# A change to a kernel

A Trainium2 kernel in raw Bass. Each change is traced through the code before it is run; then its result is given, and at the end why.

## The inputs

From the reference program:

~~~python
D_MODEL = 1024
BATCH = 1
SEQ = 256
DEPTH = 1
CHUNK = 64
EPS = 1e-6
ATTN_HEAD_DIM = 64
ATTN_WIDTH = D_MODEL // 2
ATTN_HEADS = ATTN_WIDTH // ATTN_HEAD_DIM
LEFT_CHUNKS = 8
BAND = (LEFT_CHUNKS + 1) * CHUNK
REL_CLIP = 128
N_REL = 2 * REL_CLIP + 1
DN_HEAD_DIM = 128
DN_WIDTH = D_MODEL - ATTN_WIDTH
DN_HEADS = DN_WIDTH // DN_HEAD_DIM
CONV_WIDTH = 4
MIX_WIDTH = ATTN_WIDTH + DN_WIDTH
IN_PROJ_WIDTH = 3 * ATTN_WIDTH + 4 * DN_WIDTH + 2 * DN_HEADS
PEER_HEADS = 8
PEER_KEY_DIM = 256
PEER_HALF = PEER_KEY_DIM // 2
N_KEYS = 128
N_EXPERTS = N_KEYS * N_KEYS
PEER_TOPK = 16
PEER_BLOCK = 128
HG_HEADS = 8
HG_DK = 128
HG_DV = 128
HG_KEY_WIDTH = HG_HEADS * HG_DK
HG_WIDTH = HG_HEADS * HG_DV
SB_HEADS = 16
SB_DH = 64
SB_WIDTH = SB_HEADS * SB_DH
SB_BLOCK = 128
FF_HIDDEN = (8 * D_MODEL + 3 * 256 - 1) // (3 * 256) * 256
IN_SPLITS = (HG_KEY_WIDTH, HG_KEY_WIDTH, HG_WIDTH, HG_WIDTH, SB_WIDTH, SB_WIDTH, SB_WIDTH, D_MODEL, D_MODEL)
IN_WIDTH = sum(IN_SPLITS)
def setup_inputs(seed=0):
    out = dict(first_inputs(seed))
    for name, value in second_inputs(seed + 1).items():
        if name != "x":
            out[name + "_2"] = value
    return out
def setup_inputs(seed=0):
    import zlib
    import numpy as np
    out = dict(_drawn_inputs(seed))
    spreads = {}
    factors = {'norm1_gain': 5.356,
     'attn_q_gain': 8.0,
     'attn_k_gain': 8.0,
     'attn_out_gain': 23.629,
     'dn_a_log': 3.118,
     'dn_out_gain': 7.685,
     'norm2_gain': 10.959,
     'peer_query_gain': 13.057,
     'norm1_gain_2': 3.928,
     'hg_out_norm_2': 107.8,
     'sb_q_norm_2': 40.235,
     'sb_k_norm_2': 36.854,
     'norm2_gain_2': 14.806}
    for name, (base, spread) in spreads.items():
        noise = np.random.default_rng([zlib.crc32(name.encode()), seed]).standard_normal(out[name].shape)
        drawn = base * np.exp(spread * noise) if base else spread * noise
        out[name] = jnp.asarray(drawn.astype(out[name].dtype))
    for name, factor in factors.items():
        out[name] = (out[name] * factor).astype(out[name].dtype)
    return out
~~~

## The kernel

This version passes the check below. Parts that the changes do not touch are left out, as marked.

~~~python
from contextlib import ExitStack
import concourse.bass as bass
from concourse import mybir
F32 = mybir.dt.float32
F32R = mybir.dt.float32r
U32 = mybir.dt.uint32
ALU = mybir.AluOpType
ACT = mybir.ActivationFunctionType
AX = mybir.AxisListType.X
P = 128
D = 1024
KT = D // P
S = 256
# ... lines 14 to 16 left out
SLOTS = 4
SLOT = 2048
UNIT = 512
UPC = SLOT // UNIT
BUFFERS = 4
# ... lines 22 to 28 left out
O_RING = O_W_LO + BUFFERS * UNIT
O_R = O_RING + SLOTS * SLOT
O_PICKS = O_R + P * S
# ... lines 32 to 34 left out
class Stream:
# ... lines 36 to 38 left out
    def add(self, count, source, cols, turned=False):
# ... lines 40 to 61 left out
    def issue(self, sp, upto):
        for seg in self.segments:
            start, count = seg[0], seg[1]
            lo, hi = max(self.issued, start), min(upto, start + count)
            if lo >= hi:
                continue
# ... lines 68 to 81 left out
    def __init__(self, eng, sem, done=0):
        self.eng, self.sem, self.done = eng, sem, done
# ... lines 84 to 95 left out
def build(nc, A, out):
    with ExitStack() as ctx:
        lead = ctx.enter_context(nc.sbuf_tensor("lead", [P, O_R], F32))
        mem = ctx.enter_context(nc.sbuf_tensor("mem", [P, WORDS - O_R], F32))
        mem_base = nc.sbuf_base - 4 * WORDS
        ps = ctx.enter_context(nc.psum_tensor("ps", [P, 8, 512], F32))
        psf = ps[:, :, :].rearrange("p b n -> p (b n)")
# ... lines 103 to 111 left out
        def sem(name):
            stage_sems.append(nc.alloc_semaphore(name))
            return stage_sems[-1]
# ... lines 115 to 118 left out
        def at(off, *shape):
            n = 1
            for s in shape:
                n *= s
            v = lead[:, off:off + n] if off < O_R else mem[:, off - O_R:off - O_R + n]
            if len(shape) == 2:
                v = v.rearrange("p (a b) -> p a b", b=shape[1])
            elif len(shape) == 3:
                v = v.rearrange("p (a b c) -> p a b c", b=shape[1], c=shape[2])
            return v
# ... lines 129 to 146 left out
        def atr(off, *shape):
# ... lines 148 to 151 left out
            else:
                o, tensor = off, nc.alloc_sbuf_tensor_at(f"parts{len(views)}", [P, n], F32R, offset=mem_base + 4 * off)
# ... lines 154 to 161 left out
        unit_used, mod_used = lasting_sem("unit_used"), lasting_sem("mod_tile_used")
# ... lines 163 to 203 left out
        def split_hi(act, n, g, u, rounds):
            if u == 0:
                act.wait_ge(landed[n % SLOTS], rounds * 16 + st.landed_value(n))
            act.wait_ge(unit_used, rounds * (UPC * SLOTS) + (g + 1))
            act.copy(w_hi[g % BUFFERS], st.words(n, u * UNIT, UNIT)).then_inc(hi_ready, 1)
# ... lines 209 to 219 left out
        def sum_and_cross(pe, bank, w, k, start, stop):
            pe.matmul(bank[:, 0:S], w[1], x_hi[:, k, :], start=start, stop=False, skip_group_check=True)
            return pe.matmul(bank.rearrange("p (a t) -> p a t", a=2), w[0], x_both[:, :, k, :], start=False, stop=stop,
                             skip_group_check=True)
        def product_group(pe, c, g, rounds, kind, left, norm=None):
            for k in range(KT):
# ... lines 226 to 228 left out
                parts = [w[(g + k) % BUFFERS] for w in (w_hi, w_lo)]
                if kind == "t":
                    for tt in range(TT):
                        ts = slice(tt * P, (tt + 1) * P)
                        mm = three(pe, ps[:, c % 2 * 4 + tt, :], [a[:, k, ts] for a in left], parts,
                                   k == 0, k == KT - 1)
                else:
                    for m in range(4):
                        ms = slice(m * P, (m + 1) * P)
                        mm = sum_and_cross(pe, ps[:, c % 2 * 4 + m, :], [w[:, ms] for w in parts], k, k == 0, k == KT - 1)
                mm.then_inc(unit_used, 1)
        def split_groups(eng, split, at_unit, seg, groups, evacuate, beside=None, done=0, last=True):
            n0, g0 = seg
            for c in range(groups):
                for u in range(KT):
                    if c or u >= done:
                        split(eng, n0 + 2 * c + u // UPC, g0 + KT * c + u, u % UPC, 0)
                    if u == at_unit and c:
                        eng.wait_ge(unit_used, used_value(g0 + KT * c - 1))
# ... lines 248 to 250 left out
            if last:
                eng.wait_ge(unit_used, used_value(g0 + KT * groups - 1))
# ... lines 253 to 273 left out
        def used_value(g):
            return g + 1 + BUFFERS
# ... lines 276 to 282 left out
        def turn_rows(pe, rows, s_t, b0=0):
            for q in range(4):
                transposes(pe, [(psf[:, b0 * 512 + (k * TT + tt) * P:b0 * 512 + (k * TT + tt + 1) * P],
                                 rows[:, tt, k * P:(k + 1) * P])
                                for k in (2 * q, 2 * q + 1) for tt in range(TT)]).then_inc(s_t, 1)
        def turned_hi(act, s_t, s_hi, b0=0, o_hi=O_X_HI):
            for q in range(4):
                act.wait_ge(s_t, b0 + q + 1)
                act.copy(atr(o_hi, KT * S)[:, q * 512:(q + 1) * 512], ps[:, b0 + q, :]).then_inc(s_hi, 1)
# ... lines 292 to 296 left out
        x = at(O_R, TT, D)
        O_MODS = O_R + TT * D
# ... lines 299 to 301 left out
        c_wide = at(O_R + P * S + 776 + 3 * D, KT, P // 2)
# ... lines 303 to 317 left out
        O_FILL = O_R + P * S + 776
# ... lines 319 to 324 left out
        late_tiles = [at(O_R + (4 + i) * D, D) for i in range(KT)]
# ... lines 326 to 328 left out
        gate_turned = at(O_R + 4 * D, P)[0:KT]
# ... lines 330 to 416 left out
        class FirstNorm(Norm):
# ... lines 418 to 421 left out
            def turn_out(self, act):
                for q in range(4):
                    act.wait_ge(self.s_t, q + 1)
                    act.copy(self.turned[:, 2 * q:2 * q + 2, :].rearrange("p k t -> p (k t)"), ps[:, self.bank0 + q, :])\
# ... lines 426 to 431 left out
            def parts(self, act, k):
# ... lines 433 to 442 left out
        class Turn:
# ... lines 444 to 454 left out
            def hi(self, act, q):
                act.wait_ge(self.s_t, q + 1)
                act.copy(self.pair(x_hi, q), ps[:, 4 + q, :]).then_inc(self.s_hi, 1)
# ... lines 458 to 479 left out
        (s_par, s_ext, s_ext_out, s_bias, s_sq, s_sum, s_std, s_inv) = (sem("att_" + n) for n in (
# ... lines 481 to 493 left out
        with nc.Block() as block:
            n0, g0 = n_in
# ... lines 496 to 534 left out
            def _(pe):
                pe.sem_inc(unit_used, BUFFERS)
# ... lines 537 to 545 left out
                def unit(c, g, k):
                    await_unit(pe, g, 0)
                    parts = [w[g % BUFFERS] for w in (w_hi, w_lo)]
                    b0 = 2 * (c % WIDE)
                    if c >= 3:
                        for tt in range(TT):
                            mm = three(pe, ps[:, b0 + tt, :], [a[:, k, tt * P:(tt + 1) * P] for a in (x_hi, x_lo)], parts,
                                       k == 0, k == KT - 1)
                    else:
                        for m in range(4):
                            mm = three(pe, ps[:, b0 + m // 2, m % 2 * S:(m % 2 + 1) * S],
                                       [w[:, m * P:(m + 1) * P] for w in parts], [a[:, k, :] for a in (x_hi, x_lo)],
                                       k == 0 and m % 2 == 0, k == KT - 1)
                    mm.then_inc(unit_used, 1)
# ... lines 560 to 566 left out
                for c in range(WIDE, 7):
                    pe.wait_ge(s_bank_v, 1)
                    pe.wait_ge(s_bank_a, 2 * (c - WIDE) + 1)
                    for k in range(KT):
                        unit(c, g0 + KT * (c - WIDE) + k, k)
# ... lines 572 to 596 left out
            def _(dve):
# ... lines 598 to 629 left out
                def squares_sum(tt, first):
                    dve.wait_ge(s_sq, tt + 1 + first // 4)
                    dve.tensor_reduce(tiny[:, 16 * tt + first:16 * tt + first + HA], squares[:, tt, first * DA:(first + HA) * DA]
                                      .rearrange("p (h d) -> p h d", d=DA), AX, ALU.add).then_inc(s_sum, 1)
# ... lines 634 to 642 left out
                for s in range(3 * KT):
                    split_lo(dve, n0 + s // UPC, g0 + s, s % UPC, 0)
                    if s == 0:
                        dve.wait_ge(unit_used, used_value(n_wide[KT - 1][1]))
# ... lines 647 to 670 left out
                dve.wait_ge(unit_used, used_value(g0 + KT * 3 - 1))
# ... lines 672 to 675 left out
            def _(act):
# ... lines 677 to 690 left out
                for k in range(KT):
                    norm1.columns(act, k)
                    norm1.parts(act, k)
# ... lines 694 to 696 left out
                act.copy(ba_hi, w_ba).then_inc(s_bah, 1)
                def empty(b, c):
                    act.copy(*out_of(b, c)).then_inc(s_bank_a, 1)
# ... lines 700 to 712 left out
                def root(first):
                    act.wait_ge(s_sum, 2 + first // 4)
                    act.activation(by_head(32, first), by_head(0, first), ACT.Sqrt, bias=eps, scale=1.0 / DA)\
                        .then_inc(s_std, 1)
                for s in range(3 * KT):
                    split_hi(act, n0 + s // UPC, g0 + s, s % UPC, 0)
                    if s == 0:
                        act.wait_ge(unit_used, used_value(n_wide[KT - 1][1]))
# ... lines 721 to 723 left out
                    elif s in (3, 4):
                        act.wait_ge(unit_used, used_value(n_wide[KT - 1][1] + 1))
# ... lines 726 to 728 left out
                    elif s in (7, 8):
                        act.wait_ge(unit_used, used_value(n_wide[KT - 1][1] + 2))
                        empty(s - 7, 2)
                    elif s in (9, 10):
                        act.wait_ge(unit_used, used_value(n_wide[KT - 1][1] + 3))
                        empty(s - 9, 3)
                    elif s == 11:
                        act.wait_ge(unit_used, used_value(g0 + KT - 1))
# ... lines 737 to 748 left out
                    elif s == 19:
                        act.wait_ge(unit_used, used_value(g0 + 2 * KT - 1))
# ... lines 751 to 756 left out
                act.wait_ge(unit_used, used_value(g0 + KT * 3 - 1))
# ... lines 758 to 801 left out
        with nc.Block() as block:
# ... lines 803 to 874 left out
            def _(act):
# ... lines 876 to 902 left out
                for i in range(2):
                    act.wait_ge(s_ssum, i + 1)
                    act.activation(qk_roots[:, i, :], psf[:, 2560:3584], ACT.Ln, bias=eps).then_inc(s_ln, 1)
# ... lines 906 to 910 left out
                act.copy(gcB, psf[:, 2560:3584].rearrange("p (u t) -> p u t", t=P))
            @block.tensor
            def _(pe):
# ... lines 914 to 922 left out
                def products(half):
                    def product(n, second):
                        hd = 4 * half + n
                        rows = slice(hd % 2 * DA, hd % 2 * DA + DA)
                        m = hd // 4 * 4 + hd // 2 % 2
                        q, k = qkT[rows, m, :], qkT[rows, m + 2, :]
                        if second:
                            return pe.matmul(places(hd)[1], q[:, P:S], k, start=False, stop=True, skip_group_check=True)
                        return pe.matmul(places(hd)[0], q[:, 0:P], k[:, 0:P], start=False, stop=True, skip_group_check=True)
                    product(0, False)
                    product(2, False).then_inc(s_even, 1)
                    for n in (0, 2, 1, 3):
                        product(n, True)
                    pe.wait_ge(s_even, half + 1)
                    product(1, False)
                    product(3, False).then_inc(s_sc, 1)
# ... lines 939 to 950 left out
                products(0)
# ... lines 952 to 955 left out
                products(1)
# ... lines 957 to 981 left out
                for u in range(U):
                    mm = pe.matmul(psf[:, 2560 + u * P:2560 + (u + 1) * P], g_wide[:, u, :], upper, start=True, stop=True)
# ... lines 984 to 987 left out
        T, TI = (at(O_C + 2 * 1024 + i * 512, U, HP) for i in range(2))
# ... lines 989 to 1004 left out
        with nc.Block() as block:
# ... lines 1006 to 1022 left out
            def _(act):
# ... lines 1024 to 1031 left out
                kt = psf[:, 2048:3072].rearrange("p (u t) -> p u t", t=P)
# ... lines 1033 to 1038 left out
            def _(dve):
# ... lines 1040 to 1053 left out
                gram = psf[:, 0:1024].rearrange("p (u t) -> p u t", t=P)
# ... lines 1055 to 1061 left out
                dve.tensor_tensor(AT, psf[:, 1024:2048].rearrange("p (u t) -> p u t", t=P), DT, ALU.mult).then_inc(s_L, 1)
            @block.tensor
            def _(pe):
                for b in range(2):
                    for u in range(U):
                        c, hd = divmod(u, HD)
                        q, k = conv[:, hd, c * P:(c + 1) * P], conv[:, 4 + hd, c * P:(c + 1) * P]
                        mm = pe.matmul(psf[:, b * 1024 + u * P:b * 1024 + (u + 1) * P], k, (k, q)[b], start=True, stop=True)
                    mm.then_inc(s_kk, 1)
                    if b == 0:
                        transposes(pe, [(psf[:, 2048 + u * P:2048 + (u + 1) * P],
# ... lines 1073 to 1086 left out
        with nc.Block() as block:
# ... lines 1088 to 1109 left out
            def _(pe):
# ... lines 1111 to 1120 left out
                for i in range(1, 6):
# ... lines 1122 to 1133 left out
                    if i == 1:
                        pe.wait_ge(s_silu, 3)
                        transposes(pe, [(psf[:, 3072 + u * P:3072 + (u + 1) * P],
# ... lines 1137 to 1148 left out
                for u in range(U):
                    mm = pe.matmul(psf[:, u * P:(u + 1) * P], TI_all[:, u, :], vb[:, u, :], start=True, stop=True)
# ... lines 1151 to 1181 left out
            def _(act):
                act.activation(conv[:, 8:12, :], conv[:, 8:12, :], ACT.Silu).then_inc(s_silu, 1)
                act.copy(gate_row, ps[:, 7, :]).then_inc(s_silu, 1)
                for i in range(1, 6):
                    for a in range(2):
# ... lines 1187 to 1189 left out
                        act.copy(XC[:, 4 * a:4 * a + 4, :], ps[:, a, 0:256].rearrange("p (u t) -> p u t", t=HP)).then_inc(s_xe, 1)
# ... lines 1191 to 1196 left out
                    else:
                        act.wait_ge(s_vt, 1)
                        for u in (2 * i - 4, 2 * i - 3):
                            one = act.activation(vb[:, u, :], psf[:, 3072 + u * P:3072 + (u + 1) * P], ACT.Identity,
# ... lines 1201 to 1203 left out
                act.copy(XL[0:HP, :, :], ps[0:HP, 0, :].rearrange("p (u t) -> p u t", t=HP)).then_inc(s_xe, 1)
                for rows, cols in ends:
                    act.copy(TI_all[rows, :, cols], TI[rows, :, :]).then_inc(s_diag, 1)
                act.wait_ge(s_w, 1)
                act.copy(wT, ps[:, 2, :].rearrange("p (u t) -> p u t", t=P)).then_inc(s_wT, 1)
                act.wait_ge(s_st, 1)
                act.copy(state, ps[:, 3, :].rearrange("p (u t) -> p u t", t=P)).then_inc(s_ste, 1)
# ... lines 1211 to 1221 left out
                for h in range(2):
                    act.copy(gate1[:, h * 512:(h + 1) * 512], ps[:, h, :])
# ... lines 1224 to 1268 left out
        def rows_stage(tag, seg, chunks, upto, left, dve_part, turn=None, act_after=None, first=None, last=None, beside=None, busy_after=0):
            s_steps, s_rows = sem(f"{tag}_steps"), sem(f"{tag}_rows_done")
            units = UPC * chunks
            n0, g0 = seg
            with nc.Block() as block:
# ... lines 1274 to 1279 left out
                def _(pe):
                    def half(i, tt):
                        k, c = divmod(i, 2)
                        return three(pe, ps[:, 2 * tt + c, :], [a[:, k, tt * P:(tt + 1) * P] for a in left],
                                     [w[(g0 + i) % BUFFERS] for w in (w_hi, w_lo)], k == 0, k == units // 2 - 1)
                    if turn:
                        turn.turn(pe)
                    for i in range(units - 4):
                        if turn and i % 2 == 0:
                            turn.await_k(pe, i // 2)
                        await_unit(pe, g0 + i, 0)
# ... lines 1291 to 1293 left out
                        half(i, 1).then_inc(unit_used, 1)
                    for i in range(units - 4, units):
                        if turn and i % 2 == 0:
                            turn.await_k(pe, i // 2)
                        await_unit(pe, g0 + i, 0)
                        mm = half(i, 0)
                    mm.then_inc(s_rows, 1)
                    for i in range(units - 4, units):
                        half(i, 1).then_inc(unit_used, 1)
                    keep_busy(pe, 4, busy_after)
                @block.scalar
                def _(act):
                    if turn:
                        norm_his(act, turn, seg)
                    for i in range(AHEAD if turn else 0, units):
                        split_hi(act, n0 + i // UPC, g0 + i, i % UPC, 0)
# ... lines 1310 to 1312 left out
                def _(dve):
# ... lines 1314 to 1318 left out
                    for i in range(AHEAD if turn else 0, units):
                        split_lo(dve, n0 + i // UPC, g0 + i, i % UPC, 0)
                        if beside:
                            beside(dve, i)
                    for tt in range(TT):
                        if tt == 0:
                            dve.wait_ge(s_rows, 1)
                        else:
                            dve.wait_ge(unit_used, used_value(g0 + units - 1))
                        dve_part(dve, step, tt)
        def product_rows(tt, j=0):
            return psf[:, j * 2048 + tt * D:j * 2048 + (tt + 1) * D]
# ... lines 1331 to 1357 left out
        acts = at(O_R, P, S)
        CLEAR = 83
        O_Q = O_R + CLEAR * S
# ... lines 1361 to 1377 left out
        assert O_M + 4608 <= O_R + P * S
# ... lines 1379 to 1383 left out
        with nc.Block() as block:
# ... lines 1385 to 1388 left out
            def _(sp):
                sp.dma_start(x_spill, at(O_R, TT * D)).then_inc(s_sp, 16)
# ... lines 1391 to 1455 left out
                    dve.wait_ge(s_t, b + 1)
                    dve.tensor_copy(qT[:, 2 * b:2 * b + 2, :], ps[:, b, :].rearrange("p (a t) -> p a t", t=S)).then_inc(s_tv, 1)
                for b in range(0, 8, 2):
                    dve.wait_ge(s_sc, b + 1)
                    dve.tensor_copy(score[:, 4 * b:4 * b + 4, :], ps[:, b, :].rearrange("p (a t) -> p a t", t=P)).then_inc(s_scv, 1)
            @block.scalar
            def _(act):
                def roots(c):
                    act.wait_ge(s_qa, c + 1)
                    act.wait_ge(s_qv, c + 1)
                    for i in range(4):
                        tt, hd, n = i // 2, 2 * c + i % 2, 4 * c + i
                        act.activation(at(O_Q - 4096 + n * KD, KD), qrows[:, tt, hd * KD:(hd + 1) * KD], ACT.Square,
                                       accum_out=tiny[:, n:n + 1]).then_inc(s_sq, 1)
                    act.wait_ge(s_sq, 4 * c + 4)
                    act.activation(tiny[:, 32 + 4 * c:36 + 4 * c], tiny[:, 4 * c:4 * c + 4], ACT.Sqrt, bias=eps,
                                   scale=1.0 / KD).then_inc(s_std, 1)
                def beside(c, u):
                    if c and u == 6:
                        roots(c - 1)
                norm_his(act, norm2, n_query)
                split_groups(act, split_hi, 4, n_query, 4, lambda c: act.copy(
                    qrows[:, 1, c * 512:(c + 1) * 512], ps[:, c % 2 * 4 + 1, :]).then_inc(s_qa, 1), beside, AHEAD)
                roots(3)
                for b in range(1, 8, 2):
                    act.wait_ge(s_t, b + 1)
                    act.copy(qT[:, 2 * b:2 * b + 2, :], ps[:, b, :].rearrange("p (a t) -> p a t", t=S)).then_inc(s_ta, 1)
                for b in range(1, 8, 2):
                    act.wait_ge(s_sc, b + 1)
                    act.copy(score[:, 4 * b:4 * b + 4, :], ps[:, b, :].rearrange("p (a t) -> p a t", t=P)).then_inc(s_sca, 1)
        query_sems = retired()
        GT = 4
        NB4 = P // GT
# ... lines 1489 to 1494 stand in the diff
        one2 = [at(O_ONE + 1024 + i * GT * P, GT, P) for i in range(2)]
        pair_eq = at(O_ONE, 4 * TOP, TOP)
        pair_u = at(O_ONE + 1024, 4, TOP)
        pair_of = at(O_ONE + 1088, 4, TOP)
        found = at(O_ONE + 1152, 4, TOP)
        staged = [at(O_ST + i * 512, 512) for i in range(2)]
        G = at(O_R, P, S)
        pickT = at(O_PICKS, 3, P)
        picks = [at(O_PICKS + 512 + i * P, P) for i in range(2)]
        token = at(O_PICKS + 768, 1)
        low_ix = at(O_PICKS + 832, 2, TOP)
        full_ix = at(O_PICKS + 864, 2, TOP)
        pick = lambda i, t, n=1: at(O_PICKS + i * P + t, n)
        cells = bass.AP(gate_table.tensor, 0, [[1, P * P * P], [1, 1]])
        def pair_cols(r):
            return slice(2 * TOP * r, 2 * TOP * (r + 1))
        (s_G, s_st, s_tok, s_route, s_dv, s_e, s_pair, s_gn, s_t, s_pt, s_o1, s_o2, s_gm, s_ge, s_put) = (
            sem("experts_" + n) for n in (
                "gelu", "acts_stored", "tokens", "routed", "steps", "exp", "pair_gates", "normed", "picks_transposed",
                "picksT", "onehot1", "onehot2", "gate_product", "gate_out", "gates_scattered"))
        n0, g0 = n_down
        DG = P // 4
        n1, g1 = n_up
        (s_xsum, s_xsq, s_ld, s_rd0, s_rd1, s_pr, s_ah, s_al, s_rows, s_udv) = (sem("up_" + n) for n in (
# ... lines 1519 to 1524 stand in the diff
        got = [at(o, 1024) for o in (O_ONE, O_ST)]
        UG = P // 4
        expert_sems = retired()
        a_hi, a_lo = ([atr(first, 1024)] + [atr(rest + q % 2 * 1024, 1024) for q in range(1, UG)]
                      for first, rest in ((O_ONE + 1024, O_X_HI), (O_PICKS, O_X_LO)))
        with nc.Block() as block:
            @block.gpsimd
            def _(pool):
                nc.clear_and_free_semaphores(query_sems)
                pool.iota(token, pattern=[[0, 1]], base=0, channel_multiplier=1,
                          allow_small_or_imprecise_dtypes=True).then_inc(s_tok, 1)
                pool.wait_ge(s_tok, 1)
                pool.wait_ge(s_cleared, 64)
                for hd in range(NH):
                    pool.wait_ge(s_pair, hd // 2 + 1)
                    if hd:
                        pool.wait_ge(s_put, 16 * TOP * hd)
                    for j in range(TOP):
                        c = hd * TOP + j
                        pool.indirect_dma_start(
                            out=cells, out_offset=bass.IndirectOffsetOnAxis(ap=picks[0][:, c:c + 1].bitcast(U32), axis=0),
                            in_=picks[1][:, c:c + 1], in_offset=None, compute_op=ALU.add).then_inc(s_put, 16)
                store_gate(pool)
                load_gate(pool, gate2)
            @block.sync
            def _(sp):
                st.issue(sp, n_up[0] + 24)
                sp.wait_ge(s_pr, 12)
                for i in range(KT):
                    load_late(sp, i)
                    st.issue(sp, n_up[0] + 26 + 2 * i)
                st.issue(sp, n_in2a[0])
                sp.wait_ge(s_pr, 10)
                sp.dma_start(at(O_R + TT * D, TT * D), x_spill).then_inc(s_ld, 16)
                st.issue(sp, n_in2a[0] + SLOTS)
            @block.tensor
            def _(pe):
                def gates(b):
                    pe.wait_ge(s_o1, b + 1)
                    pe.wait_ge(s_o2, b + 1)
                    if b >= 4:
                        pe.wait_ge(s_ge, b - 3)
                    for j in range(GT):
                        mm = pe.matmul(ps[:, 4 + b % 4, j * P:(j + 1) * P], one1[b % 2][:, j, :], one2[b % 2][:, j, :],
                                       start=True, stop=True)
# ... lines 1570 to 1582 stand in the diff
                                               stop=k == KT - 1 and i == 2, skip_group_check=True)
# ... lines 1584 to 1589 stand in the diff
                            gates(slot_of[u])
                def half(i, tt):
                    tile, c = divmod(i, 2)
                    q = tile // 4
                    ts = slice(tt * 512 + tile % 4 * P, tt * 512 + (tile % 4 + 1) * P)
                    return three(pe, ps[:, 4 + 2 * tt + c, :], [v[q][:, ts] for v in (a_hi, a_lo)],
                                 [w[(g1 + i) % BUFFERS] for w in (w_hi, w_lo)], tile == 0, tile == P - 1)
                pe.wait_ge(s_ge, NB4)
                for i in range(2 * P - 4):
                    if i == 8:
                        keep_busy(pe, 1, 8)
                    if i % 8 == 0:
                        pe.wait_ge(s_al, i // 8 + 1)
                    await_unit(pe, g1 + i, 0)
                    half(i, 0)
                    half(i, 1).then_inc(unit_used, 1)
                    if i == 8 * 29:
                        pe.wait_ge(s_gate, 1)
                        transposes(pe, [(ps[0:KT, 0, 0:P], mod_cols[:, 5 * KT:6 * KT])]).then_inc(s_gt, 1)
                for i in range(2 * P - 4, 2 * P):
                    await_unit(pe, g1 + i, 0)
                    mm = half(i, 0)
                mm.then_inc(s_rows, 1)
                for i in range(2 * P - 4, 2 * P):
                    half(i, 1).then_inc(unit_used, 1)
# ... lines 1615 to 1632 stand in the diff
                    act.dma_start(act_spill[:, c * 512:(c + 1) * 512], staged[c % 2]).then_inc(s_st, 16)
                def load_parts(q):
                    if q >= 2:
                        act.wait_ge(s_al, q - 1)
                    for half, table in enumerate((gate_table, act_spill)[0:1 if q == UG - 1 else 2]):
                        act.dma_start(got[q % 2][:, half * 512:(half + 1) * 512], table[:, q * 512:(q + 1) * 512])\
                            .then_inc(s_rd[q % 2], 16)
                def weights_hi(q):
                    act.wait_ge(s_pr, q + 1)
                    if q >= 2:
                        act.wait_ge(unit_used, used_value(g1 + 8 * q - 9))
                    act.copy(a_hi[q], got[q % 2]).then_inc(s_ah, 1)
                def gate_out(b):
                    act.wait_ge(s_gm, b + 1)
                    act.copy(G[:, :, P + b * GT:P + (b + 1) * GT],
# ... lines 1648 to 1657 stand in the diff
                        act.activation(v, v, ACT.Exp).then_inc(s_e, 1)
                    if u == KT * GATE0 - 5:
                        act.wait_ge(s_route, PAIRS + 1)
                        act.activation(pickT[:, 2, :], pickT[:, 2, :], ACT.Exp).then_inc(s_e, 1)
                    if u - 5 in slot_of:
                        gate_out(slot_of[u - 5])
                    if u == KT * DG - 5:
                        act.wait_ge(s_gm, NB4)
                        act.wait_ge(s_put, 16 * TOP * NH)
                        load_parts(0)
                weights_hi(0)
                for i in range(3):
                    split_hi(act, n1, g1 + i, i, 0)
                gelu(DG - 1)
                for i in range(3, 2 * P):
                    split_hi(act, n1 + i // UPC, g1 + i, i % UPC, 0)
                    q = i // 8
                    if i == 3:
                        act.wait_ge(s_st, 16 * (DG - 1))
                        load_parts(1)
                    elif i == 5:
                        load_parts(2)
                    if i % 8 == (3 if q else 6) and q + 1 < UG:
                        weights_hi(q + 1)
                    if i % 8 == 1 and q and q + 2 < UG:
                        load_parts(q + 2)
                        if q + 2 == UG - 1:
                            gelu_second(DG - 1, got[1][:, 512:1024])
                load_roots(act)
                norm_roots(act, h, x, s_xsq, s_xsum)
            @block.vector
            def _(dve):
                step = Steps(dve, s_dv)
# ... lines 1691 to 1794 left out
                            e3 = eq[:, hd * TOP:(hd + 1) * TOP, :]
                            ix = best_ix[:, 2 * NH + 2 * hd + half, :]
                            one = dve.tensor_tensor(e3, e3, ix.unsqueeze(1).to_broadcast([P, TOP, TOP]), ALU.mult)
                            yield
                        step(one)
                        step(dve.tensor_reduce(pickT[:, half, :], eq, AX, ALU.add))
                        for _ in range(5):
                            yield
                    pk = picked[:, NH:2 * NH, :]
                    step(dve.tensor_tensor(pickT[:, 2, :].rearrange("p (h j) -> p h j", j=TOP), pk,
                                           pk[:, :, 0:1].to_broadcast([P, NH, TOP]), ALU.subtract))
                    dve.drain().then_inc(s_route, 1)
                def gated_onehots(b):
                    if b >= 2:
                        dve.wait_ge(s_gm, b - 1)
                    for j in range(GT):
                        one = dve.tensor_scalar(one1[b % 2][:, j, :], iota, pick(0, b * GT + j), None, ALU.is_equal)
                    one.then_inc(s_o1, 1)
                    for j in range(GT):
                        one = dve.tensor_scalar(one2[b % 2][:, j, :], iota, pick(1, b * GT + j), pick(2, b * GT + j),
                                                ALU.is_equal, ALU.mult)
                    one.then_inc(s_o2, 1)
                def weights(q):
                    dve.wait_ge(s_rd[q % 2], 32 * (q // 2 + 1) - (16 if q == UG - 1 else 0))
                    dve.wait_ge(s_G, q + 2 if q == UG - 1 else q + 1)
                    v = got[q % 2].rearrange("p (h i t) -> p h i t", i=4, t=P)
                    dve.tensor_tensor(v, v, G[:, 4 * q:4 * q + 4, :].rearrange("p i (h t) -> p h i t", t=P), ALU.mult)\
                        .then_inc(s_pr, 1)
                def weights_lo(q):
                    dve.wait_ge(s_ah, q + 1)
                    dve.tensor_tensor(a_lo[q], got[q % 2], a_hi[q].bitcast(F32), ALU.subtract).then_inc(s_al, 1)
                for u in range(KT * DG):
                    if u == KT * DG - 1:
# ... lines 1828 to 1833 stand in the diff
                            route = pair_routing(r)
                        for _ in range(3 if v % 2 else 2):
                            next(route, None)
                        if v == GU - 2:
                            for _ in route:
                                pass
                    else:
                        if u == GU * PAIRS:
                            route = routing()
                        for _ in range(3 if u % 4 == 3 else 2):
                            next(route, None)
                    if 1 <= r <= PAIRS:
                        if v == 1:
                            gate = pair_gates(r - 1)
                        if 1 <= v <= 3:
                            next(gate, None)
                    if u == KT * GATE0 - 6:
                        for _ in route:
                            pass
                    if u == KT * GATE0 - 3:
                        dve.wait_ge(s_e, PAIRS + 1)
                        g3 = pickT[:, 2, :].rearrange("p (a j) -> p a j", j=TOP)
                        step(dve.tensor_reduce(tiny[:, 64:72], g3, AX, ALU.add))
                        step(dve.reciprocal(tiny[:, 72:80], tiny[:, 64:72]))
                        dve.tensor_tensor(g3, g3, wide(tiny[:, 72:80], TOP), ALU.mult).then_inc(s_gn, 1)
                    if u == KT * GATE0 + 1:
                        dve.wait_ge(s_t, 1)
                        dve.tensor_copy(at(O_PICKS, 3 * P), psf[:, 2048:2048 + 3 * P]).then_inc(s_pt, 1)
                        dve.wait_ge(s_pt, 1)
                    if u in slot_of:
                        gated_onehots(slot_of[u])
                weights_lo(0)
                step = Steps(dve, s_udv)
                split_lo(dve, n1, g1, 0, 0)
# ... lines 1868 to 1885 left out
                for tt in range(TT):
                    if tt == 0:
                        dve.wait_ge(s_rows, 1)
                    else:
                        dve.wait_ge(unit_used, used_value(g1 + 2 * P - 1))
                    step(dve.tensor_tensor(x[:, tt, :], psf[:, 2048 + tt * D:2048 + (tt + 1) * D], gate2, ALU.mult))
                    dve.tensor_tensor(x[:, tt, :], x[:, tt, :], x_back[:, tt, :], ALU.add).then_inc(s_xsum, 1)
        O_F = O_R + TT * D
# ... lines 1894 to 1897 left out
        O_W = O_P2 + TT * N_P2
        norm3 = Norm("norm1_2", h, x, gain_cols[:, 2, :])
        HH = 8
        NB = HH * S
# ... lines 1902 to 1906 left out
        cross = at(O_W + 5 * NB, HH, P)
# ... lines 1908 to 1926 left out
        n0, g0 = n_in2a
# ... lines 1928 to 1936 left out
        (s_d, s_e, s_z, s_m, s_p, s_dv, s_cross, s_o, s_oc, s_osq, s_ostd, s_oinv, s_gate) = (
# ... lines 1938 to 1940 left out
        (s_col, s_sq, s_sum, s_std, s_rstd, s_qkn, s_tr, s_ev_v, s_ev_a, s_sc, s_zc, s_abs, s_exp, s_sln, s_sp, s_r, s_df,
# ... lines 1942 to 1946 left out
        with nc.Block() as block:
# ... lines 1948 to 1962 left out
            def _(pe):
                def unit(v):
                    c, k = divmod(v, KT)
                    await_unit(pe, g0 + v, 0)
                    parts = [w[(g0 + v) % BUFFERS] for w in (w_hi, w_lo)]
                    for tt in range(TT):
                        mm = three(pe, ps[:, c % 2 * 2 + tt, :], [a[:, k, tt * P:(tt + 1) * P] for a in (x_hi, x_lo)],
                                   parts, k == 0, k == KT - 1)
                    mm.then_inc(unit_used, 1)
                def out_unit(v):
# ... lines 1973 to 1975 left out
                    await_unit(pe, g0 + v, 0)
                    parts = [w[(g0 + v) % BUFFERS] for w in (w_hi, w_lo)]
                    for tt in range(TT):
                        mm = three(pe, ps[:, 2 * tt + c, :], [a[:, k, tt * P:(tt + 1) * P] for a in (x_hi, x_lo)],
                                   parts, k == 0, k == KT - 1)
                    mm.then_inc(unit_used, 1)
                def level(i):
# ... lines 1983 to 1990 left out
                    for u in range(2 * HH):
# ... lines 1992 to 1995 left out
                        mm = pe.matmul(psf[:, 2048 + u * P:2048 + (u + 1) * P], k, q, start=True, stop=True)
                    mm.then_inc(s_m, 1)
                def across():
                    pe.wait_ge(s_p, 8)
                    pe.wait_ge(s_z, 8)
                    for hd in range(HH):
                        mm = pe.matmul(psf[:, 2048 + hd * P:2048 + (hd + 1) * P], Z[7 % ZB][:, hd, 0:P], Z[7 % ZB][:, hd, P:S],
                                       start=True, stop=True)
                    mm.then_inc(s_m, 1)
                def read_out():
                    pe.wait_ge(s_cross, 1)
                    for tt in range(TT):
                        for hd in range(HH):
                            o = psf[:, 2048 + tt * D + hd * P:2048 + tt * D + (hd + 1) * P]
                            v = [p2[:, j, hd * P:(hd + 1) * P] for j in range(TT)]
                            mm = pe.matmul(o, sT[:, hd * TT + tt, :], v[tt], start=True, stop=tt == 0)
                            if tt:
                                mm = pe.matmul(o, cross[:, hd, :], v[0], start=False, stop=True)
# ... lines 2014 to 2069 left out
                for c in range(G_V):
# ... lines 2071 to 2073 left out
                    product_group(pe, c, g0 + KT * c, 0, "f", (x_hi, x_lo), norm3)
# ... lines 2075 to 2136 left out
            def _(dve):
                step = Steps(dve, s_dv)
                def unit(v):
                    split_lo(dve, n0 + v // UPC, g0 + v, v % UPC, 0)
# ... lines 2141 to 2191 left out
                def take(i):
                    dve.wait_ge(s_m, i + 1)
                    if i == 0:
                        dve.wait_ge(s_zero, 1)
                        step(dve.copy_predicated(sT, ident.bitcast(U32).unsqueeze(1).to_broadcast([P, 2 * HH, P]),
                                                 psf[:, 2048:4096].rearrange("p (u t) -> p u t", t=P)))
                    else:
# ... lines 2199 to 2201 left out
                        step(dve.copy_predicated(later(sT), mask.unsqueeze(1).to_broadcast([P, 2 * HH, P // (2 * s_), s_]),
                                                 later(psf[:, 2048:4096].rearrange("p (u t) -> p u t", t=P))))
                    dve.drain().then_inc(s_p, 1)
                def squares_sum(i):
                    tt, half = i % 2, i // 2
                    dve.wait_ge(s_sq, i + 1)
                    dve.tensor_reduce(tiny[:, 32 * tt + 16 * half:32 * tt + 16 * half + 16],
                                      sq[i % 2].rearrange("p (h d) -> p h d", d=SD), AX, ALU.add).then_inc(s_sum, 1)
# ... lines 2210 to 2296 left out
                for v in range(V_S, V_W):
# ... lines 2298 to 2303 left out
                    elif s == 3:
                        dve.wait_ge(s_m, 9)
                        dve.tensor_copy(cross, psf[:, 2048:3072].rearrange("p (u t) -> p u t", t=P)).then_inc(s_cross, 1)
                    elif s == 5:
                        dve.wait_ge(s_o, 1)
                        dve.tensor_copy(p2[:, 0, 0:D], psf[:, 2048:3072]).then_inc(s_oc, 1)
# ... lines 2310 to 2366 left out
            def _(act):
                def unit(v):
                    split_hi(act, n0 + v // UPC, g0 + v, v % UPC, 0)
                def empty(c):
                    col = 512 * P2_BLOCK[c - G_V]
                    act.wait_ge(unit_used, used_value(g0 + KT * c + 7))
                    act.copy(p2[:, :, col:col + 512], ps[:, c % 2 * 2:c % 2 * 2 + 2, :]).then_inc(s_bank_a, 1)
# ... lines 2374 to 2385 left out
                def squares(i):
                    tt, half = i % 2, i // 2
                    if i >= 2:
                        act.wait_ge(s_sum, i - 1)
                    act.wait_ge(s_bank_a, G_H + 2 * half + 2)
                    act.activation(sq[i % 2], p2[:, tt, (2 + half) * D:(3 + half) * D], ACT.Square).then_inc(s_sq, 1)
                def out_squares(first, last):
                    act.wait_ge(s_oc, 2)
                    act.wait_ge(s_sum, 4)
# ... lines 2395 to 2402 left out
                def take_qk(j):
                    for b in (1, 3):
# ... lines 2405 to 2411 left out
                        else:
                            one = act.copy(qkT[j % 2][:, 6:8, :], v)
# ... lines 2414 to 2429 left out
                for v in range(AHEAD, V_H):
                    unit(v)
                    c = v // KT - 1
                    if v % KT == 3 and 0 <= c < G_V:
                        act.wait_ge(unit_used, used_value(g0 + KT * c + 7))
                        if c:
                            act.wait_ge(s_bank_v, c)
                        act.copy(qf_cross, ps[:, c % 2 * 4:c % 2 * 4 + 4, S:2 * S]).then_inc(s_bank_a, 1)
# ... lines 2438 to 2440 left out
                for v in range(V_H, V_S):
# ... lines 2442 to 2450 left out
                    elif r == 6 and i == 7:
                        act.wait_ge(s_sum, 4)
                        act.activation(std2, tiny[:, 0:64], ACT.Sqrt, bias=eps, scale=1.0 / SD).then_inc(s_std, 1)
                for v in range(V_S, V_W):
# ... lines 2455 to 2461 left out
                    elif s == 5:
                        act.wait_ge(s_o, 1)
                        act.copy(p2[:, 1, 0:D], psf[:, 3072:4096]).then_inc(s_oc, 1)
# ... lines 2465 to 2534 left out
        ff_sum = [at(O_R + 24576 + i * 4 * S, 4, S) for i in range(2)]
        s_cross, s_sum, s_ga, s_prod, s_fh, s_fl = (sem("ff_" + n) for n in (
# ... lines 2537 to 2542 left out
        with nc.Block() as block:
# ... lines 2544 to 2551 left out
            def _(pe):
                keep_busy(pe, 7, 6)
                norm4.turn(pe)
                for c in range(FG):
                    if c >= 2:
                        pe.wait_ge(s_sum, c - 1)
# ... lines 2558 to 2565 left out
                pe.wait_ge(s_sum, FG - 1)
                for i in range(FU - 4):
                    ready(i)
                    half(i, 0)
                    half(i, 1).then_inc(unit_used, 1)
# ... lines 2571 to 2574 left out
                for i in range(FU - 4, FU):
                    half(i, 1).then_inc(unit_used, 1)
            @block.scalar
            def _(act):
                def cross(c):
                    if c - 2 >= GA:
                        act.wait_ge(s_prod, c - 1 - GA)
                    act.copy(ff_sum[c % 2], ps[:, c % 2 * 4:c % 2 * 4 + 4, S:2 * S]).then_inc(s_cross, 1)
                def beside(c, u):
                    if u == 6 and 1 <= c <= GA + 1:
                        act.wait_ge(s_sum, c)
# ... lines 2586 to 2590 left out
                def high(c):
# ... lines 2592 to 2594 left out
                    act.copy(ff_hi.piece(t), ff[:, t:t + n, :]).then_inc(s_fh, 1)
                norm_his(act, norm4, n_ffi)
                split_groups(act, split_hi, 4, n_ffi, FG, cross, beside, AHEAD, last=False)
                for i in range(FU):
# ... lines 2599 to 2601 left out
                    elif i == 2:
                        act.wait_ge(unit_used, used_value(g_o - 1))
                        cross(FG - 1)
            @block.vector
            def _(dve):
                def tiles(c):
                    n, skip = (4, 0) if c > GA else (2, 2)
                    return 4 * c + skip - FT, n, skip
                def total(c):
                    dve.wait_ge(s_cross, c + 1)
                    dve.tensor_tensor(ff_sum[c % 2], ps[:, c % 2 * 4:c % 2 * 4 + 4, 0:S], ff_sum[c % 2], ALU.add)\
                        .then_inc(s_sum, 1)
                def product(c):
                    t, n, skip = tiles(c)
                    dve.wait_ge(s_ga, GA + 1)
                    dve.wait_ge(s_sum, c + 1)
# ... lines 2618 to 2624 left out
                def low_part(c):
                    t, n, _ = tiles(c)
# ... lines 2627 to 2631 left out
                for i in range(FU):
# ... lines 2633 to 2635 left out
                    elif i == 3:
                        dve.wait_ge(unit_used, used_value(g_o - 1))
# ... lines 2638 to 2641 left out
                for tt in range(TT):
                    if tt == 0:
                        dve.wait_ge(s_rows, 1)
                    else:
                        dve.wait_ge(unit_used, used_value(g_o + FU - 1))
# ... lines 2647 to 2652 left out
def kernel(**inputs):
# ... lines 2654 to 2658 left out
    for name in NAMES:
        a = np.ascontiguousarray(inputs[name])
        if name == "w_ada":
            tiles = a[0].T.reshape(48, P, D).copy()
            tiles[2 * KT:3 * KT] = a[0][:, 2 * D:3 * D].reshape(KT, P, D)
            a = np.ascontiguousarray(tiles.reshape(24, 2, P, D).transpose(0, 2, 1, 3).reshape(24, P, 2 * D))
# ... lines 2665 to 2680 left out
~~~

## The check

Each version is built for the chip and then run in the instruction-level simulator with its race detector on. The run must end, and the outputs must be finite and agree with the reference within bounds. A version can fail by a data race, a semaphore race, a deadlock, NaN or inf, wrong values, a read of memory that it has not written, or a refusal by the build. The simulator fills memory that was never written with NaN and refuses most reads of bytes that still belong to an earlier tile. The race detector takes semaphore waits and drains, with what follows from them, as order. Queue order serves between TensorE's matmuls and transposes, except in the row-tile case below; on another engine it does not order a compute instruction's write after an earlier compute instruction's read, whatever the distance. It also counts as data races, when nothing orders them, two engines on one PSUM bank and 32-partition quadrant, reads included; two matmuls from different row tiles of one tiling mode into one bank and quadrant; and two Pool instructions in which different Q7 cores both read or both write the same 16 partitions, the cores being counted from each operand's start partition. A wait on an engine's compute instruction covers its earlier compute instructions. Most reads of SBUF or PSUM bytes last written under another tensor's name are refused, padding included.

## Change 1, to the kernel above

~~~diff
--- before.py
+++ after.py
@@ -1489,6 +1489,8 @@
         GATE0 = 20
         PAIRS = NH // 2
         GU = 19
+        SPLIT = (12, 17)
+        act_sum = [at(O_R + (72 + 4 * i) * S, 4, S) for i in range(2)]
         slots = [8 * c + u for c in range(GATE0, 31) for u in (1, 4, 6)][:NB4]
         slot_of = {u: b for b, u in enumerate(slots)}
         one1 = [at(O_ONE + i * GT * P, GT, P) for i in range(2)]
@@ -1519,6 +1521,7 @@
             "x_rows", "x_squares", "x_loaded", "acts_loaded0", "acts_loaded1", "weights", "weights_hi", "weights_lo",
             "rows_done", "steps"))
         s_rd = (s_rd0, s_rd1)
+        s_cross, s_sum = sem("experts_cross_copied"), sem("experts_summed")
         s_late, s_gate, s_gt, s_gtc, s_grow = (sem(n) for n in (
             "late_tiles_loaded", "gate_column", "gate_turned", "gate_turned_out", "gate2_row"))
         x_back = at(O_R + TT * D, TT, D)
@@ -1570,13 +1573,20 @@
                     mm.then_inc(s_gm, 1)
                 for c in range(DG):
                     if c >= 2:
-                        pe.wait_ge(s_G, c - 1)
+                        if SPLIT[0] <= c - 2 < SPLIT[1]:
+                            pe.wait_ge(s_sum, c - 1 - SPLIT[0])
+                        else:
+                            pe.wait_ge(s_G, c - 1)
                     for k in range(KT):
                         u = KT * c + k
                         await_unit(pe, g0 + u, 0)
                         parts = [w[(g0 + u) % BUFFERS] for w in (w_hi, w_lo)]
                         for m in range(4):
                             ms = slice(m * P, (m + 1) * P)
+                            if SPLIT[0] <= c < SPLIT[1]:
+                                mm = sum_and_cross(pe, ps[:, (c + 1) % 2 * 4 + m, :], [w[:, ms] for w in parts], k,
+                                                   k == 0, k == KT - 1)
+                                continue
                             for i, (a, b) in enumerate(((0, 0), (0, 1), (1, 0))):
                                 mm = pe.matmul(ps[:, c % 2 * 2 + m // 2, m % 2 * S:(m % 2 + 1) * S], parts[a][:, ms],
                                                (x_hi, x_lo)[b][:, k, :], start=k == 0 and i == 0 and m % 2 == 0,
@@ -1584,6 +1594,7 @@
                         mm.then_inc(unit_used, 1)
                         if u == KT * GATE0 - 2:
                             pe.wait_ge(s_gn, 1)
+                            pe.wait_ge(s_sum, SPLIT[1] - SPLIT[0])
                             transposes(pe, [(psf[:, 2048 + i * P:2048 + (i + 1) * P], pickT[:, i, :])
                                             for i in range(3)]).then_inc(s_t, 1)
                         if u in slot_of:
@@ -1615,18 +1626,28 @@
                 keep_busy(pe, 1, 18)
             @block.scalar
             def _(act):
+                def cross(c):
+                    act.wait_ge(unit_used, used_value(g0 + KT * c + 7))
+                    act.copy(act_sum[c % 2], ps[:, (c + 1) % 2 * 4:(c + 1) % 2 * 4 + 4, S:2 * S]).then_inc(s_cross, 1)
+                def products(c):
+                    if SPLIT[0] <= c < SPLIT[1]:
+                        return act_sum[c % 2]
+                    return psf[:, c % 2 * 1024:(c % 2 + 1) * 1024].rearrange("p (m t) -> p m t", t=S)
                 def gelu(c):
-                    act.wait_ge(unit_used, used_value(g0 + KT * c + 7))
+                    if SPLIT[0] <= c < SPLIT[1]:
+                        act.wait_ge(s_sum, c + 1 - SPLIT[0])
+                    else:
+                        act.wait_ge(unit_used, used_value(g0 + KT * c + 7))
                     if c:
                         act.wait_ge(s_st, 16 * c)
-                    tiles = psf[:, c % 2 * 1024:(c % 2 + 1) * 1024].rearrange("p (m t) -> p m t", t=S)
+                    tiles = products(c)
                     first = act.activation(G[:, 4 * c:4 * c + 4, 0:P], tiles[:, :, 0:P], ACT.Gelu)
                     if c == DG - 1:
                         first.then_inc(s_G, 1)
                     else:
                         gelu_second(c, staged[c % 2])
                 def gelu_second(c, row):
-                    tiles = psf[:, c % 2 * 1024:(c % 2 + 1) * 1024].rearrange("p (m t) -> p m t", t=S)
+                    tiles = products(c)
                     act.activation(row.rearrange("p (m t) -> p m t", t=P), tiles[:, :, P:S], ACT.Gelu).then_inc(s_G, 1)
                 def store(c):
                     act.wait_ge(s_G, c + 1)
@@ -1648,10 +1669,16 @@
                              ps[:, 4 + b % 4, :].rearrange("p (t i) -> p i t", i=P)).then_inc(s_ge, 1)
                 for u in range(KT * DG):
                     split_hi(act, n0 + u // UPC, g0 + u, u % UPC, 0)
-                    if u % 8 == 3 and u > 8:
-                        gelu(u // 8 - 1)
-                    if u % 8 == 4 and u > 8:
-                        store(u // 8 - 1)
+                    c, v = u // 8 - 1, u % 8
+                    inside = SPLIT[0] <= c < SPLIT[1]
+                    if v == 0 and SPLIT[0] < c <= SPLIT[1]:
+                        store(c - 1)
+                    if v == 3 and inside:
+                        cross(c)
+                    if v == (7 if inside else 3) and c >= 0:
+                        gelu(c)
+                    if v == 4 and c >= 0 and not inside:
+                        store(c)
                     if u % GU == GU - 1 and u // GU < PAIRS:
                         act.wait_ge(s_route, u // GU + 1)
                         v = picks[1][:, pair_cols(u // GU)]
@@ -1828,6 +1855,11 @@
                         dve.wait_ge(s_ge, NB4)
                         weights(0)
                     split_lo(dve, n0 + u // UPC, g0 + u, u % UPC, 0)
+                    if u % 8 == 5 and 8 * (SPLIT[0] + 1) <= u < 8 * (SPLIT[1] + 1):
+                        c = u // 8 - 1
+                        dve.wait_ge(s_cross, c + 1 - SPLIT[0])
+                        dve.tensor_tensor(act_sum[c % 2], ps[:, (c + 1) % 2 * 4:(c + 1) % 2 * 4 + 4, 0:S], act_sum[c % 2], ALU.add)\
+                            .then_inc(s_sum, 1)
                     r, v = divmod(u, GU)
                     if r < PAIRS:
                         if v == 0:
~~~

### Trace

1. Hunks in order.
 - Constants: `SPLIT = (12, 17)`. `act_sum` is two [P, 4, 256] views at rows 72-75 and 76-79 of the `G` area.
 - Semaphores: `s_cross`, `s_sum`.
 - TensorE: another wait before chunks 14-18. Chunks 12-16 go through `sum_and_cross` on banks `(c + 1) % 2 * 4` onward. An added wait precedes the pick transposes.
 - ScalarE functions: `cross`, `products`, and the altered waits of `gelu`.
 - ScalarE loop: new positions for `cross`, `gelu` and `store`.
 - VectorE loop: an in-place add at `u % 8 == 5`.

2. Banks. Chunk 10 uses banks 0-1 and chunk 11 uses 2-3. Chunks 12, 14 and 16 use 4-7; 13 and 15 use 0-3. Chunk 17 uses 2-3 and 18 uses 0-1.
 - Chunk 12: no printed user of banks 4-7 comes earlier in this block.
 - Chunk 13: c-2 = 11 lies outside `SPLIT`, so `s_G >= 12`. That is `gelu(11)` finished, and with it `gelu(10)`.
 - Chunks 14, 15, 16: `s_sum >= 1, 2, 3`, the adds of chunks 12, 13, 14 in the same banks.
 - Chunk 17: `s_sum >= 4`, chunk 15 drained from banks 0-3.
 - Chunk 18: `s_sum >= 5`; its banks 0-1 were last used by 15.
 - Chunk 19: `s_G >= 18`, `gelu(17)` done with banks 2-3.
 Every bank is free before its next writer.

3. Can ScalarE and VectorE meet on one bank? `cross(c)` reads columns S:2S after `used_value(g0 + KT * c + 7)`. The add reads columns 0:S only after `s_cross >= c - 11`, which that copy raises on completion. TensorE comes back after `s_sum`. While `cross(13)` reads banks 0-3, chunk 14 writes 4-7. At chunk 17 TensorE writes banks 2-3 while chunk 16 is read from 4-7. No pair shares a bank unordered.

4. Bits and values. At k = 0 the low-weight matmul starts on `bank[:, 0:S]`. The Trainium skill's PSUM page says such a start clears the bits of the whole 2 KiB bank in the written quadrants. The second matmul, start=False over 512 columns, adds on 0:S and overwrites on S:2S. Later k add to both. The two halves sum to lo·hi + hi·hi + hi·lo, the three products of the old loop. The output is 512 fp32, exactly one bank. Only the last matmul of each unit carries `unit_used`, and `continue` leaves `mm` set for it. The definition of `x_both` is left out; `sum_and_cross` already pairs it with `x_hi`.

5. Bank 4 afterwards. The transposes into `psf[:, 2048...]` run after u = 158 and wait `s_sum >= 5`. The fifth add is at VectorE's u = 141, so the count arrives and chunk 16 has left bank 4. The one-hot products in banks 4-7 start at u = 161, behind it on TensorE.

6. ScalarE positions, with c = u//8 - 1.
 - First trips: u = 11 gives `gelu(0)`, u = 12 `store(0)`, as before. For u = 3 and 4, c = -1 is excluded.
 - Chunk 11: `gelu` at 99, `store` at 100.
 - Chunk 12: `cross` at 107, `gelu` at 111, `store` at 112 (c = 13, v = 0).
 - Chunk 14: 123, 127, 128. Chunk 16: 139, 143, 144.
 - Chunk 17: `gelu` at 147, `store` at 148.
 - Last: c = 30 at 251 and 252; `gelu(31)` stands after the loop.
 Each store is issued once and in order, so `s_st >= 16 * c` can be met only by stores 0 to c-1. `s_G` still reaches c+1 after chunk c. The local `v` is overwritten by `picks[1]...` only after its last test.

7. Reuse of `act_sum`. Does `cross(14)` overwrite slot 0 while `gelu(12)` still reads it? Queue order alone does not order a write after a read on ScalarE. `store(12)` at 112 executes `act.wait_ge(s_G, c + 1)`, that is 13, raised by the second activation of chunk 12, and it covers the first. This wait precedes 123. Likewise `store(13)` at 120 precedes `cross(15)` at 131, and `store(14)` at 128 precedes `cross(16)` at 139. VectorE's add on the slot is covered because `gelu(c)` waited `s_sum >= c - 11`.

8. Rows 72-79 against other tenants. `gelu(18)` writes rows 72-75 at u = 155 and `gelu(19)` rows 76-79 at 163. Both follow the `s_G >= 17` wait of `store(16)` at 144. `gate_out` writes columns 128-255 of all rows from u = 166, also later. While live, the slots see `gelu` writes only to rows 48-67. The square scratch of the query block, `O_Q - 4096`, covers rows 67-82; `roots(3)` waits `s_sq` at 16 and that block has ended. Routing data printed as based on `O_Q` begin at row 83. Late tiles take rows 16-47. The full list of hidden buffers is left out, and nothing printed places one in rows 72-79.

9. Are the bytes written, under one name? `at` returns `mem` for these offsets. `cross` fills all 4 × 256 words of the slot before the add reads it, and the add fills it again before Gelu. The `G` views are also `mem`. No NaN or foreign-name read arises.

10. Deadlock. For chunk 14, `cross` at u = 123 needs unit 119; `split_hi` of unit 123 already needed it. The add at 125 needs that copy and parts up to 125, all earlier on ScalarE. `gelu(14)` at 127 needs the add at 125. TensorE's chunk 16 starts at unit 128 and needs the same add. Could VectorE be held before 125 by `s_e`? That count comes from ScalarE at u = 19r + 18, ahead of VectorE's use at 19r + 20, and the pair phase ends by u = 76 + 3. Every dependency points to an earlier u, and the last, 141 before 144, holds too.

11. Legality and counts. The add has one PSUM and one SBUF input; the PSUM page allows one PSUM input to a VectorE instruction. The copy moves fp32 out of four banks in the form the feed-forward stage uses. The adds occur at u = 109, 117, 125, 133, 141: five increments, matching `SPLIT[1] - SPLIT[0]`. Both semaphores are made before `expert_sems = retired()`, so they are retired with the stage. Rebinding the names `s_cross` and `s_sum` affects no printed later use, since later stages assign them again.

12. Weighing. No printed line shows a race, cycle or wrong product. The riskiest access is `cross(c)` rewriting the slot that `gelu(c - 2)` read on the same engine, closed by `act.wait_ge(s_G, c + 1)` in `store(c - 2)`. What remains is a hidden tenant of rows 72-79. The forecast is that the version passes.

Verdict before the run: it passes the check (chance of passing: 86 in 100).

### Result

The version passed the check.

## Why change 1 passed

A near version deadlocked:

~~~text
DeadlockException: Deadlock detected!
simulate(): machine quiescent with 21 timeline(s) still parked — deadlock:
  core 0 I-11505: parked on SemWait { wait: SyncWait { sync_type: semaphore, id: 104, ant_name: Some("hi_ready"), wait_mode: sem_ge_imm, wait_value: Some(213), wait_reg: None }, receive_overhead_ns: 7 }
  core 0 I-18497: parked on SemWait { wait: SyncWait { sync_type: semaphore, id: 105, ant_name: Some("lo_ready"), wait_mode: sem_ge_reg, wait_value: None, wait_reg: Some("SP_tmp_3860") }, receive_overhead_ns: 0 }
[cut]
~~~

From that version to this one:

~~~diff
--- before.py
+++ after.py
@@ -1577,5 +1577,5 @@
                             pe.wait_ge(s_sum, c - 1 - SPLIT[0])
                         else:
-                            pe.wait_ge(s_G, c if c == SPLIT[0] + 1 else c - 1)
+                            pe.wait_ge(s_G, c - 1)
                     for k in range(KT):
                         u = KT * c + k
~~~

The version most easily breaks where chunk 13 takes banks 0-3, still holding chunks 10 and 11. For c = 13, `pe.wait_ge(s_G, c - 1)` asks for 12, raised by `gelu(11)`. ScalarE issues that at u = 99, and its split there needs only unit 95, so TensorE can go on to unit 104. The wait is also enough: chunk 12 lies in banks 4-7, so nothing of it has to be drained first.

The near version asked for 13 there, which `gelu(12)` raises. Inside `SPLIT` that Gelu stands at v = 7, u = 111. `split_hi` waits `rounds * (UPC * SLOTS) + (g + 1)` on `unit_used`, which starts at `BUFFERS` = 4, so the split of unit 108 needs unit 104 finished. TensorE holds unit 104 until `gelu(12)`; ScalarE cannot pass 108 to reach it. That cycle comes from the code. The message shows parked waits on `hi_ready` (213) and `lo_ready` and is cut. It does not name `s_G`, so these are likely followers of the cycle. The differing line is the only change between the two runs.

On a chip. No chip run of this version is shown, and a pass in the simulator leaves that open.

The trace in hindsight. The forecast was right. Step 2 decided the bank side: chunk 13 needs `s_G >= 12`, with `gelu(10)` and `gelu(11)` done. Step 10 argued against deadlock with chunks 14 and 16 and the general claim that "Every dependency points to an earlier u". The claim holds for chunk 13 (99 before 104), but that entry, the one the near version broke, was not run by hand. Steps 4 and 8 rested partly on left-out lines: the definition of `x_both` and possible tenants of rows 72-79. The pass settles both for the simulator only.

To carry over. When a stage moves a consumer later in a loop whose splits run only `BUFFERS` units ahead, check each TensorE wait at the entry chunk: the ScalarE position that raises the count must be reachable without the unit that TensorE is holding back.
